# A change to a kernel

A Trainium2 kernel in Tile. Each change is traced through the code before it is run; then its result is given, and at the end why.

## The inputs

From the reference program:

~~~python
D_MODEL = 1024
BATCH = 1
SEQ = 512
DEPTH = 1
ML_HEADS = 4
ML_HEAD_DIM = 128
ML_WIDTH = ML_HEADS * ML_HEAD_DIM
ML_CHUNK = 128
CONV_WIDTH = 4
ATT_Q_HEADS = 8
ATT_KV_HEADS = 2
ATT_HEAD_DIM = 64
ATT_WIDTH = ATT_Q_HEADS * ATT_HEAD_DIM
ATT_KV_WIDTH = ATT_KV_HEADS * ATT_HEAD_DIM
WINDOW = 128
ROPE_THETA = 10000.0
D_MIX = ML_WIDTH + ATT_WIDTH
COL_SIZES = (2 * ML_WIDTH, ML_WIDTH, ML_WIDTH, ML_HEADS, ML_HEADS, ATT_WIDTH, ATT_KV_WIDTH, ATT_KV_WIDTH)
SPLIT_POINTS = tuple(sum(COL_SIZES[:i + 1]) for i in range(len(COL_SIZES) - 1))
D_IN_PROJ = sum(COL_SIZES)
N_GROUPS = 4
EXPERTS_PER_GROUP = 8
N_EXPERTS = N_GROUPS * EXPERTS_PER_GROUP
TOP_K_INNER = 2
D_EXPERT = 256
LN_EPS = 1e-5
ALPHA = (2.0 * DEPTH) ** 0.25
BETA = (8.0 * DEPTH) ** -0.25
kernel_name = "hymba_mlstm_swa_hiermoe_deepnorm"
~~~

## The kernel

This version passes the check below. Parts that the changes do not touch are left out, as marked.

~~~python
from itertools import chain
import numpy as np
import concourse.bass as bass
import concourse.tile as tile
from concourse import mybir
from concourse._compat import with_exitstack
from concourse.masks import make_identity
F32 = mybir.dt.float32
F32R = mybir.dt.float32r
BF16 = mybir.dt.bfloat16
F16 = mybir.dt.float16
I32 = mybir.dt.int32
U32 = mybir.dt.uint32
AF = mybir.ActivationFunctionType
OP = mybir.AluOpType
AX = mybir.AxisListType
ENG = mybir.EngineType
T = 512
DM = 1024
NCH = 4
P = 128
DIN = 2824
NE = 32
DE = 256
CAP = 64
NBLK = 48
ALPHA = 2.0 ** 0.25
EPS = 1e-5
BIG = 200000.0
SLOT = 1056
N0, NM, NR, NX = 12, 18, 10, 0
XPAIRS = 1
NV = 2
def ap_of(src, offset, dims):
    return bass.AP(tensor=src.tensor, offset=src.offset + offset, ap=dims)
@with_exitstack
def layer_kernel(ctx, tc, x, w_in, conv_w, conv_b, gate_bias, norm_w, sinks, w_out, ln1_w, ln1_b,
                 w_gr, b_gr, w_er, b_er, w_gate, w_up, w_down, ln2_w, ln2_b, cos_t, sin_t, out,
                 dbg=None):
    nc = tc.nc
    V, A, G, TE, SP = nc.vector, nc.scalar, nc.gpsimd, nc.tensor, nc.sync
    C = ctx.enter_context(tc.tile_pool(name="consts", bufs=1))
    W = ctx.enter_context(tc.tile_pool(name="small", bufs=2))
    PS = ctx.enter_context(tc.tile_pool(name="psum", bufs=1, space=bass.MemoryType.PSUM))
    DR = ctx.enter_context(tc.tile_pool(name="dram", bufs=1, space=bass.MemoryType.DRAM))
    ctx.enter_context(tc.manual_schedule(engines={ENG.SP}))
    pools = {}
    def open_pool(key, n, size, side):
        cm = tc.tile_pool(name=key, bufs=n, side=side, reuse_waits="tile")
        pools[key] = (cm, cm.__enter__(), size)
    def close_pool(key):
        pools.pop(key)[0].__exit__(None, None, None)
    def slot(name, dt=F32, pool="mix"):
        _, p_, n = pools[pool]
        return p_.tile([P, n], dt, tag="s", name=name)
    free = []
    def open_ring(key, n, side):
        open_pool(key, n, DM, side)
        free.extend([key] * n)
    def rslot(name):
        key = free.pop(0)
        return slot(name, pool=key)[:, :DM], key
    open_ring("ring0", N0, "left")
    open_pool("mix", NM, SLOT, "left")
    open_pool("wr", NR, SLOT, "left")
    open_pool("xt", 8, DM, "right")
    def bank(name, n=512, tag="m"):
        return PS.tile([P, n], F32, tag=tag, name=name, bufs={"m": 4, "t": 2, "pj": 2}[tag])
    def show(name, ap):
        if dbg is not None and name in dbg:
            SP.dma_start(dbg[name], ap)
    x2 = x.rearrange("b s d -> (b s) d")
    o2 = out.rearrange("b s d -> (b s) d")
    win = w_in[0]
    yd = DR.tile([2 * T, DM], F32, name="yd")
    COLS = [(2048, 264), (2312, 256), (2568, 256)] + [(256 * i, 256) for i in range(8)]
    raws = {}
    def load_w(i):
        c0, n = COLS[i]
        r = []
        for h in range(2):
            t = slot("wraw", pool="wr")[:, :4 * n].rearrange("p (j n) -> p j n", j=4)
            SP.dma_start(t, ap_of(win, h * 512 * DIN + c0, [[DIN, P], [P * DIN, 4], [1, n]]))
            r.append(t)
        raws[i] = r
    xc = []
    for c in range(NCH):
        t = slot("xc")[:, :DM]
        SP.dma_start(t, x2[c * P:(c + 1) * P])
        xc.append(t)
        if c == 0:
            load_w(0)
    ident = C.tile([P, P], F32, name="ident")
    make_identity(nc, ident)
    def bload(t, src, n):
        G.dma_start(t, ap_of(src, 0, [[0, P], [1, n]]))
        return t
    gbias = bload(C.tile([P, 8], F32, name="gbias"), gate_bias, 8)
    def par(*steps):
        steps = list(steps)
        while steps:
            for g in list(steps):
                if next(g, True):
                    steps.remove(g)
    def split(hi, lo, src, eng=V):
        A.activation(hi, src, AF.Copy)
        eng.tensor_tensor(lo, src, hi, op=OP.subtract)
    def mm3(o, lh, ll, rh, rl, start, stop):
        TE.matmul(o, lh, rh, start=start, stop=False)
        TE.matmul(o, ll, rh, start=False, stop=False)
        TE.matmul(o, lh, rl, start=False, stop=stop)
    def rsqrt(o, v, n):
        G.tensor_scalar(o, v, EPS, None, op0=OP.add)
        G.tensor_tensor(o, o, mhalf[:, 0:n], op=OP.pow)
    def ln_apply(xin, st, w, b, xo):
        mv = W.tile([P, 2], F32, name="lnmv")
        V.bn_aggr(mv, st)
        rs = W.tile([P, 1], F32, name="lnrs")
        rsqrt(rs, mv[:, 1:2], 1)
        for h in range(2):
            hs = slice(h * 512, (h + 1) * 512)
            V.scalar_tensor_tensor(xin[:, hs], xin[:, hs], mv[:, 0:1], w[:, hs], op0=OP.subtract,
                                   op1=OP.mult)
            V.scalar_tensor_tensor(xo[:, hs], xin[:, hs], rs, b[:, hs], op0=OP.mult, op1=OP.add)
    xh = [slot("xh", F32R, "xt").rearrange("p (j n) -> p j n", j=2) for _ in range(4)]
    xl = [slot("xl", F32R, "xt").rearrange("p (j n) -> p j n", j=2) for _ in range(4)]
    def x_t(c):
        for g in range(2):
            p_ = bank("xt", tag="t").rearrange("p (j n) -> p j n", j=4)
            for j in range(4):
                k = g * 4 + j
                TE.transpose(p_[:, j], xc[c][:, k * P:(k + 1) * P], ident)
            for h in range(2):
                q = g * 2 + h
                split(xh[q][:, :, c * P:(c + 1) * P], xl[q][:, :, c * P:(c + 1) * P],
                      p_[:, 2 * h:2 * h + 2])
    ws = {}
    def split_w(i):
        raw = raws.pop(i)
        n = COLS[i][1]
        r = []
        for h in range(2):
            hi = slot("wh", F32R, "wr")[:, :4 * n].rearrange("p (j n) -> p j n", j=4)
            lo = slot("wl", F32R, "wr")[:, :4 * n].rearrange("p (j n) -> p j n", j=4)
            split(hi, lo, raw[h])
            r.append((hi, lo))
        ws[i] = r
    def xs_mm(o, i, c):
        for j in range(8):
            hi, lo = ws[i][j // 4]
            cs = slice(c * P, (c + 1) * P)
            mm3(o, xh[j // 2][:, j % 2, cs], xl[j // 2][:, j % 2, cs], hi[:, j % 4], lo[:, j % 4],
                j == 0, j == 7)
    tq = {}
# ... lines 155 to 157 left out
    gates = C.tile([P, NCH, 8], F32, name="gates")
    def unit_att(i, c):
        n = COLS[i][1]
        off = [0, 264, 520][i]
        p_ = bank("pj", tag="pj")
        xs_mm(p_[:, :n], i, c)
        if i == 0:
            tq[c] = slot("tq")
            V.tensor_add(gates[:, c], p_[:, 0:8], gbias)
            A.copy(tq[c][:, 8:264], p_[:, 8:264])
        elif i == 1:
            A.copy(tq[c][:, off:off + n], p_[:, :n])
        else:
            A.copy(tq[c][:, off:648], p_[:, :648 - off])
            A.copy(av[:, c], p_[:, 648 - off:n])
    qk = [slot("qk")[:, :DM].rearrange("p (j n) -> p j n", j=2) for _ in range(4)]
    def qk_of(m):
        return qk[m // 2][:, m % 2]
    def unit_qk(m):
        i, half = 3 + m // 2, m % 2
        p_ = bank("pj", tag="pj")
        for j in range(8):
            hi, lo = ws[i][j // 4]
            a = hi[:, j % 4, half * P:(half + 1) * P]
            b = lo[:, j % 4, half * P:(half + 1) * P]
            mm3(p_, a, b, xh[j // 2][:, j % 2], xl[j // 2][:, j % 2], j == 0, j == 7)
        cv = slot("conv")
        acc, th = cv[:, 0:T], cv[:, T:2 * T]
        A.activation(acc, p_, AF.Identity, bias=cb[:, m:m + 1], scale=cw[:, 3, m:m + 1])
        for j in range(3):
            s = 3 - j
            V.scalar_tensor_tensor(acc[:, s:], p_[:, :T - s], cw[:, j, m:m + 1], acc[:, s:],
                                   op0=OP.mult, op1=OP.add)
        A.activation(th, acc, AF.Tanh, scale=0.5)
        V.scalar_tensor_tensor(qk_of(m), th, 1.0, acc, op0=OP.add, op1=OP.mult)
    va = [slot("va")[:, :2 * 516].rearrange("p (c h d) -> p c h d", c=2, h=4) for _ in range(2)]
    og = [slot("og")[:, :DM].rearrange("p (c n) -> p c n", c=2) for _ in range(2)]
    for t in va:
        V.memset(t[:, :, :, 128:129], 1.0)
    def unit_v(i, h):
        hf = i - 7
        p_ = bank("pj", tag="pj").rearrange("p (c n) -> p c n", c=2)
        for a in range(2):
            xs_mm(p_[:, a], i, 2 * h + a)
        A.copy(va[h][:, :, 2 * hf:2 * hf + 2, 0:128], p_.rearrange("p c (h d) -> p c h d", h=2))
    def unit_o(i, h):
        hf = i - 9
        hs = slice(hf * 256, (hf + 1) * 256)
        p_ = bank("pj", tag="pj").rearrange("p (c n) -> p c n", c=2)
        for a in range(2):
            xs_mm(p_[:, a], i, 2 * h + a)
        A.activation(og[h][:, :, hs], p_, AF.Tanh, scale=0.5)
        V.scalar_tensor_tensor(og[h][:, :, hs], og[h][:, :, hs], 1.0,
                               nw[:, None, hs].to_broadcast([P, 2, 256]), op0=OP.add, op1=OP.mult)
    kT = slot("kT")[:, :DM].rearrange("p (v n) -> p v n", v=2)
    attT = [slot("attT")[:, :DM].rearrange("p (c g n) -> p c g n", c=2, g=4) for _ in range(2)]
    rq, pr, den = {}, {}, {}
    def rope(c):
        s = slot("rope")
        rq[c] = s
        q4 = tq[c][:, 8:520].rearrange("p (h t d) -> p h t d", h=8, t=2)
        k4 = tq[c][:, 520:648].rearrange("p (h t d) -> p h t d", h=2, t=2)
        o4 = s[:, 0:512].rearrange("p (h t d) -> p h t d", h=8, t=2)
        rt = slot("rtmp")
        u4 = rt[:, 0:512].rearrange("p (h t d) -> p h t d", h=8, t=2)
        cs = cosd[:, c].rearrange("p (t d) -> p t d", t=2)
        sn = sind[:, c].rearrange("p (t d) -> p t d", t=2)
        G.tensor_mul(o4, q4, cs[:, None].to_broadcast([P, 8, 2, 32]))
        for t in range(2):
            G.tensor_mul(u4[:, :, t], q4[:, :, 1 - t], sn[:, None, t].to_broadcast([P, 8, 32]))
        G.tensor_add(o4, o4, u4)
        w4 = rt[:, 512:768].rearrange("p (a v t d) -> p a v t d", a=2, v=2, t=2)
        G.tensor_mul(w4[:, 0], k4, cs[:, None].to_broadcast([P, 2, 2, 32]))
        for t in range(2):
            G.tensor_mul(w4[:, 1, :, t], k4[:, :, 1 - t], sn[:, None, t].to_broadcast([P, 2, 32]))
        kr = s[:, 512:768].rearrange("p (v u d) -> p v u d", v=2, u=2)
        for u in range(2):
            G.tensor_add(kr[:, :, u], w4[:, 0].rearrange("p v t d -> p v (t d)"),
                         w4[:, 1].rearrange("p v t d -> p v (t d)"))
    def att_t(c):
        s = rq[c]
        p_ = bank("qt", tag="t").rearrange("p (j n) -> p j n", j=4)
        for j in range(4):
            TE.transpose(p_[:, j], s[:, j * P:(j + 1) * P], ident)
        A.copy(attT[c // 2][:, c % 2], p_)
        p2 = bank("kt", tag="t").rearrange("p (j n) -> p j n", j=4)
        for v in range(2):
            TE.transpose(p2[:, v], s[:, 512 + v * P:512 + (v + 1) * P], ident)
        A.copy(kT[:, :, c * P:(c + 1) * P], p2[:, 0:2])
    def att_s(c, v):
        if v == 0:
            pr[c] = slot("pr")[:, :DM].rearrange("p (h n) -> p h n", h=8)
            den[c] = W.tile([P, 5, 8], F32, name="den")
# ... lines 251 to 253 left out
        for a in range(2):
            for b in range(2):
                h = 4 * v + 2 * a + b
                rows = slice(64 * b, 64 * b + 64)
                o = pe[b][:, a] if c else pe[b][:, a, 1]
                TE.matmul(o, attT[c // 2][rows, c % 2, h // 2], kT[rows, v, k0:(c + 1) * P], start=True, stop=True)
        smv = sm.rearrange("p (a b) n -> p b a n", b=2)
        for b in range(2):
            if c:
                A.copy(smv[:, b], pe[b][:, :, 0])
            else:
                G.memset(smv[:, b], -1e30)
        for b in range(2):
# ... lines 267 to 282 left out
    def att_p(c, v):
        p_ = bank("pt", tag="t").rearrange("p (h n) -> p h n", h=4)
        for h in range(4):
            TE.transpose(p_[:, h], pr[c][:, 4 * v + h], ident)
        t = slot("pT")[:, :DM].rearrange("p (t h n) -> p t h n", t=2, h=4)
        pT[c, v] = t
        V.tensor_mul(t[:, 1], p_, triu[:, None].to_broadcast([P, 4, P]))
        if c:
            V.tensor_mul(t[:, 0], p_, kprev[:, None].to_broadcast([P, 4, P]))
    def att_o(c):
        p_ = bank("av")
        for t in ((0, 1) if c else (1,)):
            for v in range(2):
                TE.matmul(p_[64 * v:64 * v + 64], av[:, c - 1 + t, 64 * v:64 * v + 64],
                          pT[c, v][:, t].rearrange("p h n -> p (h n)"),
                          start=(t == 0 or c == 0), stop=(t == 1))
        A.copy(attT[c // 2][:, c % 2], p_.rearrange("p (g n) -> p g n", g=4))
    rows = slot("rows")
    lfp = rows[:, 768:896].rearrange("p (c h) -> p c h", c=NCH)
    ip = rows[:, 896:1024].rearrange("p (c h) -> p c h", c=NCH)
    V.memset(lfp, 0.0)
    V.memset(ip, 0.0)
    row = [rows[:, i * P:(i + 1) * P] for i in range(6)]
    mcol = C.tile([P, 4], F32, name="mcol")
    tok = C.tile([P, 4, NCH, 4], F32, name="tok")
    dec = C.tile([P, NCH, 4], F32, name="dec")
    V.memset(mcol, 0.0)
    def gates_lf():
        f = gates[:, :, 4:8]
        u = W.tile([P, NCH, 4], F32, name="glf")
        V.scalar_tensor_tensor(u, f, -1.0, f, op0=OP.mult, op1=OP.min)
        A.activation(u, u, AF.Exp)
        A.activation(u, u, AF.Ln, bias=1.0)
        V.scalar_tensor_tensor(lfp[:, :, 0:4], f, 0.0, u, op0=OP.min, op1=OP.subtract)
        V.tensor_copy(ip[:, :, 0:4], gates[:, :, 0:4])
    def gates_rows():
        l2 = lfp.rearrange("p c h -> p (c h)")
        p_ = bank("gr", tag="t")
# ... lines 321 to 334 left out
        V.tensor_tensor(ab, ab, cm, op=OP.add)
# ... lines 336 to 340 left out
    def gates_tok():
        p_ = bank("gt", tag="t").rearrange("p (q n) -> p q n", q=4)
        for q, r in enumerate((1, 3, 4, 5)):
            TE.transpose(p_[:, q], row[r], ident)
        V.tensor_copy(tok, p_.rearrange("p q (c h) -> p q c h", c=NCH)[:, :, :, 0:4])
        V.tensor_scalar(tok[:, 3], tok[:, 3], 0.25 * 128.0 ** -0.5, None, op0=OP.mult)
        p2 = bank("gd", tag="t")
        TE.matmul(p2[:, 0:P], mcol[:, 2:3].to_broadcast([P, P]), ident, start=True, stop=True)
        V.tensor_copy(dec, p2[:, 0:P].rearrange("p (c h) -> p c h", c=NCH)[:, :, 0:4])
    st = {}
    hml = {}
    def ml_w(c):
        p_ = bank("mw").rearrange("p (h n) -> p h n", h=4)
        TE.matmul(p_, identb, negm[:, None].to_broadcast([P, 4, P]), start=True, stop=False)
        for h in range(4):
            r = 32 * c + h
            TE.matmul(p_[:, h], ident[:, r:r + 1].to_broadcast([P, P]), row[2], start=False, stop=h == 3)
        st[c] = slot("st")[:, :DM].rearrange("p (t h n) -> p t h n", t=2, h=4)
        for h in range(4):
            A.activation(st[c][:, 0, h], p_[:, h], AF.Exp, bias=tok[:, 0, c, h:h + 1])
    def ml_s(c):
        p_ = bank("ms").rearrange("p (h n) -> p h n", h=4)
        cs = slice(c * P, (c + 1) * P)
# ... lines 364 to 373 left out
    def ml_n(c):
        cs = slice(c * P, (c + 1) * P)
# ... lines 376 to 380 left out
        sm = W.tile([P, 4, 4], F32, name="mls")
# ... lines 382 to 401 left out
        bs = W.tile([P, 4, 6], F32, name="mlb")
        mv = W.tile([P, 4, 2], F32, name="mlmv")
# ... lines 404 to 410 left out
    def ml_g(c):
        hc = hml[c // 2][:, c % 2].rearrange("p h d -> p (h d)")
        V.tensor_mul(hc, hc, og[c // 2][:, c % 2])
# ... lines 414 to 427 left out
    def part(e, i):
        src = (w_gate, w_up, w_down)[i // 2][0]
        a = src[e] if isinstance(e, int) else src[bass.ds(e, 1)].rearrange("o k n -> (o k) n")
        a = a.rearrange("(p j) n -> p j n", p=P)
        return a[:, i - 4] if i >= 4 else a[:, 4 * (i % 2):4 * (i % 2) + 4]
    def load_part(e, i):
        t, key = rslot("we")
        keys.append(key)
        if i < 4:
            t = t.rearrange("p (j n) -> p j n", j=4)
        SP.dma_start(t, part(e, i))
        return t
    keys = []
    def release(p, down):
        free.extend(keys[12 * p + 8:12 * p + 12] if down else keys[12 * p:12 * p + 8])
    loads = [(p, i, b) for p in range(16) for i in range(6) for b in range(2)]
    pairs = {p: ([], []) for p in range(16)}
    def prefetch(n):
        while loads and n > 0:
            p, i, b = loads.pop(0)
            pairs[p][b].append(load_part(2 * p + b, i))
            n -= 1
    def load_pair(es):
        r = ([], [])
        for i in range(6):
            for b in range(2):
                r[b].append(load_part(es[b], i))
        return r
    def need(i):
        if i not in raws:
            load_w(i)
        split_w(i)
# ... lines 460 to 467 left out
    identb = C.tile([P, P], BF16, name="identb")
    G.tensor_copy(identb, ident)
    onesb = C.tile([P, P], BF16, name="onesb")
    G.memset(onesb, 1.0)
    def tri(name, mult, op, dt=F32, val=1.0, fill=0.0):
        t = C.tile([P, P], F32, name=name) if dt == F32 else W.tile([P, P], F32, name="trif", bufs=1)
        G.memset(t, val)
        G.affine_select(t, t, pattern=[[mult, P]], compare_op=op, fill=fill, base=0,
                        channel_multiplier=-mult)
        if dt == F32:
            return t
        u = C.tile([P, P], dt, name=name)
        G.tensor_copy(u, t)
        return u
    sink = bload(C.tile([P, 8], F32, name="sink"), sinks, 8)
# ... lines 483 to 487 left out
    cw = C.tile([P, 4, 8], F32, name="cw")
    for j in range(4):
        G.dma_start(cw[:, j], ap_of(conv_w, j * DM, [[1, P], [P, 8]]))
    cb = C.tile([P, 8], F32, name="cb")
# ... lines 492 to 496 left out
    ntriu = C.tile([P, P], F32, name="ntriu")
    G.tensor_scalar(ntriu, triu, -1.0, None, op0=OP.mult)
    kprev = C.tile([P, P], F32, name="kprev")
# ... lines 500 to 502 left out
    rw = C.tile([P, 8, 36], F32, name="rw")
    G.dma_start(rw[:, :, 0:4], ap_of(w_gr, 0, [[4, P], [4 * P, 8], [1, 4]]))
    G.dma_start(rw[:, :, 4:36], ap_of(w_er, 0, [[32, P], [32 * P, 8], [1, 32]]))
    rb = C.tile([P, 36], F32, name="rb")
    G.dma_start(rb[:, 0:4], ap_of(b_gr, 0, [[0, P], [1, 4]]))
    G.dma_start(rb[:, 4:36], ap_of(b_er, 0, [[0, P], [1, 32]]))
    mhalf = C.tile([P, 4], F32, name="mhalf")
    G.memset(mhalf, -0.5)
    iot = C.tile([P, 2 * P], F32, name="iot")
    G.iota(iot, pattern=[[1, 2 * P]], base=0, channel_multiplier=0, allow_small_or_imprecise_dtypes=True)
    iot64 = C.tile([P, 7], F32, name="iot64")
    G.iota(iot64, pattern=[[64, 7]], base=64, channel_multiplier=0, allow_small_or_imprecise_dtypes=True)
    destc = C.tile([P, NCH, 2], F32, name="destc")
    G.iota(destc, pattern=[[P, NCH], [T, 2]], base=1, channel_multiplier=1,
           allow_small_or_imprecise_dtypes=True)
    zt = slot("zt")[:, :DM]
# ... lines 519 to 571 left out
    x1, x1h, x1l, amh, mlm, pys = [], [], [], {}, {}, {}
    def pair_of(d, c, name):
        if c // 2 not in d:
            d[c // 2] = [slot(name, F32R)[:, :DM].rearrange("p (c k n) -> p c k n", c=2, k=4)
                         for _ in range(2)]
        return [t[:, c % 2] for t in d[c // 2]]
    def att_split(c):
        hi, lo = pair_of(amh, c, "ams")
        split(hi, lo, attT[c // 2][:, c % 2])
    def ml_split(c):
        p_ = bank("mt", tag="t").rearrange("p (h n) -> p h n", h=4)
        for h in range(4):
            TE.transpose(p_[:, h], hml[c // 2][:, c % 2, h], ident)
        hi, lo = pair_of(mlm, c, "mls")
        split(hi, lo, p_)
    def out_mm(c, att, halves=(0, 1)):
        hi, lo = pair_of(amh if att else mlm, c, "")
        if att:
            pys[c] = [bank("py", tag="pj" if c == 2 else "m") for _ in range(2)]
        for h in halves:
            hs = slice(h * 512, (h + 1) * 512)
            for k in range(4):
                wh, wl = wos[4 * att + k]
                mm3(pys[c][h], hi[:, k], lo[:, k], wh[:, hs], wl[:, hs], bool(att) and k == 0,
                    not att and k == 3)
    def vec(name, src, t=None):
        t = slot(name)[:, :DM] if t is None else t
        SP.dma_start(t, ap_of(src, 0, [[0, P], [1, DM]]))
        return t
    ohs = C.tile([P, NCH, NE], BF16, name="ohs")
    rsc = slot("rsc")
    oh = rsc[:, 768:1024].rearrange("p (c k e) -> p c k e", c=NCH, k=2)
    rank = C.tile([P, NCH, 2], F32, name="rank")
    idf = C.tile([P, NCH, 2], F32, name="idf")
    cola = C.tile([P, NCH, 2], F32, name="cola")
    cwt = C.tile([P, NCH, 2], F32, name="cwt")
    gl8s = [C.tile([P, 8], F32, name=f"gl8{i}") for i in range(NCH)]
# ... lines 609 to 611 left out
    def norm_a(c, halves=(0, 1)):
        xc_ = x1[c]
        if c not in n1:
            n1[c] = (W.tile([P, 2, 6], F32, name="lnst"), W.tile([P, 4], F32, name="lnmv"))
        s6, mv = n1[c]
        for h in halves:
            hs = slice(h * 512, (h + 1) * 512)
            V.scalar_tensor_tensor(xc_[:, hs], xc_[:, hs], ALPHA, pys[c][h], op0=OP.mult, op1=OP.add)
            V.bn_stats(s6[:, h], xc_[:, hs])
        if 1 in halves:
            V.bn_aggr(mv[:, 0:2], s6)
            rsqrt(mv[:, 2:3], mv[:, 1:2], 1)
# ... lines 624 to 642 left out
    def x1_split(c):
        v = x1[c].rearrange("p (q j) -> p j q", j=8)
        x1h.append(slot("x1h", F32R)[:, :DM].rearrange("p (j q) -> p j q", j=8))
        x1l.append(slot("x1l", F32R)[:, :DM].rearrange("p (j q) -> p j q", j=8))
        split(x1h[c], x1l[c], v, G)
    xts = {}
    def route_t(c):
        xt = slot("x1T")[:, :DM].rearrange("p (j n) -> p j n", j=8)
        xts[c] = xt
        for g in range(2):
            p_ = bank("rt", tag="t").rearrange("p (j n) -> p j n", j=4)
            for j in range(4):
                k = 4 * g + j
                TE.transpose(p_[:, j], x1[c][:, k * P:(k + 1) * P], ident)
            A.copy(xt[:, 4 * g:4 * g + 4], p_)
    pls = {}
    def route_m(c):
        pls[c] = bank("lg")
        for j in range(8):
            TE.matmul(pls[c][:, 0:36], xts[c][:, j], rw[:, j], start=j == 0, stop=j == 7)
    rds = {}
    def route_d(c):
        lg = W.tile([P, 36], F32, name="lg", bufs=4)
# ... lines 666 to 670 left out
        gm = W.tile([P, 8], F32, name="gm", bufs=4)
        gi = W.tile([P, 8], U32, name="gi")
# ... lines 673 to 676 left out
        r = W.tile([P, 12], F32, name="rr", bufs=4)
        V.tensor_copy(r[:, 3:4], gi[:, 0:1])
        yield
        og_ = W.tile([P, 4], F32, name="ohg")
        V.tensor_scalar(og_, iot[:, 0:4], r[:, 3:4], -1e30, op0=OP.not_equal, op1=OP.mult)
        yield
        le = lg[:, 4:36].rearrange("p (g e) -> p g e", g=4)
        V.tensor_add(le, le, og_[:, :, None].to_broadcast([P, 4, 8]))
        yield
        ev = W.tile([P, 8], F32, name="ev", bufs=4)
        ix = W.tile([P, 8], U32, name="ix")
# ... lines 688 to 692 left out
        yield
        V.tensor_tensor(oh[:, c], iot[:, None, 0:NE].to_broadcast([P, 2, NE]),
                        idf[:, c, :, None].to_broadcast([P, 2, NE]), op=OP.is_equal)
        yield
        V.tensor_add(ohs[:, c], oh[:, c, 0], oh[:, c, 1])
        yield
        rds[c] = (r, gm, ev)
    def route_w(c):
        r, gm, ev = rds[c]
        V.tensor_scalar(r[:, 0:1], gm[:, 0:1], -1.0, None, op0=OP.mult)
        yield
        ex = W.tile([P, 4], F32, name="rex")
        A.activation(ex, gl8s[c][:, 0:4], AF.Exp, bias=r[:, 0:1], accum_out=r[:, 1:2])
        V.tensor_sub(r[:, 7:8], ev[:, 1:2], ev[:, 0:1])
        yield
        A.activation(r[:, 8:9], r[:, 7:8], AF.Exp)
        V.reciprocal(r[:, 2:3], r[:, 1:2])
        yield
        V.tensor_scalar(r[:, 9:10], r[:, 8:9], 1.0, None, op0=OP.add)
        yield
        V.reciprocal(r[:, 9:10], r[:, 9:10])
        yield
        V.tensor_mul(cwt[:, c, 0:1], r[:, 9:10], r[:, 2:3])
        yield
        V.tensor_mul(r[:, 10:11], r[:, 8:9], r[:, 9:10])
        yield
        V.tensor_mul(cwt[:, c, 1:2], r[:, 10:11], r[:, 2:3])
        yield
    def route_r(c):
# ... lines 722 to 725 left out
        t2 = W.tile([P, 2, NE], F32, name="rkt")
        V.tensor_mul(t2, oh[:, c], pk[:, None, 0:NE].to_broadcast([P, 2, NE]))
        yield
        V.tensor_reduce(rank[:, c], t2, axis=AX.X, op=OP.add)
        yield
        V.scalar_tensor_tensor(cola[:, c], idf[:, c], float(CAP), rank[:, c], op0=OP.mult, op1=OP.add)
        yield
        u = W.tile([P, 2], F32, name="over")
        V.tensor_scalar(u, rank[:, c], CAP - 0.5, BIG, op0=OP.is_gt, op1=OP.mult)
        yield
        V.tensor_add(cola[:, c], cola[:, c], u)
        yield
    def hot_tiles():
        return (slot("oh")[:, :DM].rearrange("p (c s) -> p c s", c=NCH),
                slot("ohr", F32R)[:, :DM].rearrange("p (c s) -> p c s", c=NCH))
    def hot(ts, c, col):
        V.tensor_scalar(ts[0][:, c], iot, col[:, 0:1], None, op0=OP.is_equal)
        yield
        V.scalar_tensor_tensor(ts[1][:, c], iot, col[:, 1:2], ts[0][:, c], op0=OP.is_equal, op1=OP.add)
        yield
    def pick(p_, j2, o, c, g, n=2):
        for s, w in enumerate((x1h, x1l)):
            TE.matmul(p_[:, j2, 0:P * n], w[c][:, 2 * g + j2], o[:, c, 0:P * n], start=c == 0 and s == 0 and j2 == 0,
                      stop=c == NCH - 1 and s == 1 and j2 == 1)
    def pick_out(xs, p_, g, n=2):
        d = xs[g // 2][:, 2 * (g % 2):2 * (g % 2) + 2, 0:P * n]
        if g % 2:
            V.tensor_copy(d, p_[:, :, 0:P * n])
        else:
            A.copy(d, p_[:, :, 0:P * n])
    def xs_tiles():
        return [slot("xs")[:, :DM].rearrange("p (j n) -> p j n", j=4) for _ in range(2)]
    def hots(p):
        ts, steps = hots_of(p)
        par(steps)
        return ts[1]
    def hots_of(p):
        ts = hot_tiles()
        def steps():
            t = W.tile([P, 8], F32, name="pcol")
            V.tensor_scalar(t, cola.rearrange("p c k -> p (c k)") if p < 16 else q[:, 6], -float(P * p),
                            None, op0=OP.add)
            yield
            for c in range(NCH):
                yield from hot(ts, c, t[:, 2 * c:2 * c + 2])
        return ts, steps()
    def pairs_x(o, n):
        xs = xs_tiles()
        for g in range(4):
            p_ = bank("xp", tag="t").rearrange("p (j n) -> p j n", j=2)
            for j in range(2):
                for c in range(NCH):
                    pick(p_, j, o, c, g, n)
            pick_out(xs, p_, g, n)
        return xs
    oh0 = None
    def first_hot(c):
        nonlocal oh0
        if c == 0:
            oh0 = hot_tiles()
        return hot(oh0, c, cola[:, c])
    xp0 = []
    def first_pick(c):
        if c == 0:
            xp0.extend(bank("xp", tag=t).rearrange("p (j n) -> p j n", j=2) for t in ("pj", "pj", "m", "m"))
        for g in range(4):
            for j in range(2):
                pick(xp0[g], j, oh0[1], c, g)
    NP = 16 + XPAIRS
    def pair_gu(xs, b, wa, wb):
        pg = bank("pg")
        for u in range(2):
            for j in range(8):
                for ab, w in enumerate((wa, wb)):
                    TE.matmul(pg[64 * ab:64 * ab + 64, 256 * u:256 * u + 256],
                              xs[j // 4][:, j % 4, P * b + 64 * ab:P * b + 64 * ab + 64], w[2 * u + j // 4][:, j % 4],
                              start=j == 0, stop=j == 7)
        return pg
    def pair_h(pg, h=None):
        h = slot("hid")[:, 0:DE] if h is None else h
        A.activation(h, pg[:, 0:256], AF.Silu)
        V.tensor_mul(h, h, pg[:, 256:512])
        return h
    def dn_mm(h, wt, ht=None):
        ph = bank("ph", tag="t")[:, 0:256].rearrange("p (j n) -> p j n", j=2)
        hv = h.rearrange("p (q j) -> p j q", j=2)
        for j in range(2):
            TE.transpose(ph[:, j], hv[:, j], ident)
        ht = (slot("ht")[:, 0:256] if ht is None else ht).rearrange("p (j n) -> p j n", j=2)
        V.tensor_copy(ht, ph)
        py = [bank("yo"), bank("yo")]
        for j in range(2):
            for ab in range(2):
                w = wt(ab, 4 + j)
                for u in range(2):
                    TE.matmul(py[u][64 * ab:64 * ab + 64], ht[:, j, 64 * ab:64 * ab + 64],
                              w[:, 512 * u:512 * u + 512], start=j == 0, stop=j == 1)
        return py
    def put(ys, si):
        G.indirect_dma_start(out=yd[:, :], out_offset=bass.IndirectOffsetOnAxis(ap=si, axis=0),
                             in_=ys, in_offset=None, bounds_check=2 * T - 1, oob_is_err=False)
    def scaled(py, cs, ys=None):
        ys = slot("ys")[:, :DM] if ys is None else ys
        A.activation(ys[:, 0:512], py[0], AF.Copy, scale=cs)
        V.tensor_scalar(ys[:, 512:1024], py[1], cs, None, op0=OP.mult)
        return ys
    def finish(py, si, cs, ys=None):
        put(scaled(py, cs, ys), si)
    def held(*w):
        return lambda ab, i: w[ab][i]
    def pair_dn(h, wa, wb, si, cs):
        finish(dn_mm(h, held(wa, wb)), si, cs)
    q = C.tile([P, 7, 8], F32, name="slq")
    rk8 = rank.rearrange("p c k -> p (c k)")
    id8 = idf.rearrange("p c k -> p (c k)")
    idxs = C.tile([P, NBLK // 2], I32, name="idxs")
    eid = C.tile([1, 16], I32, name="eid")
    more = C.tile([1, 2], I32, name="more")
    xcn = C.tile([NE, 10], F32, name="xcn")
    xi = C.tile([P, NE], F32, name="xi")
    xb = C.tile([P, NE], F32, name="xb")
    tv = C.tile([P, 2, NBLK // 2], F32, name="tv")
    cws = C.tile([P, NBLK // 2], F32, name="cws")
    tabs = []
    def slots_a():
        pn = bank("cnt")
        for c in range(NCH):
            TE.matmul(pn[0:NE, 0:1], ohs[:, c], onesb[:, 0:1], start=c == 0, stop=c == NCH - 1)
        V.tensor_copy(xcn[:, 8:9], pn[0:NE, 0:1])
        yield
        V.tensor_scalar(xcn[:, 0:7], iot64[0:NE], xcn[:, 8:9], None, op0=OP.is_lt)
        yield
        V.tensor_reduce(xcn[:, 9:10], xcn[:, 0:7], axis=AX.X, op=OP.add)
        yield
    def slots_b():
        ohr = slot("ohrk")[:, 0:512].rearrange("p (a e) -> p a e", a=8)
        ohb = slot("ohbk")[:, 0:768].rearrange("p (a t e) -> p a t e", a=8, t=2)
        c8 = cwt.rearrange("p c k -> p (c k)")
        tabs.extend((ohr, ohb))
        px = bank("xcum")
        xcb = xcn[:, 9:10].to_broadcast([NE, P])
        TE.matmul(px[:, 0:NE], xcb, triu[0:NE, 0:NE], start=True, stop=True)
        V.tensor_copy(xi, px[:, 0:NE])
        yield
        TE.matmul(px[:, 64:64 + NE], xcb, ident[0:NE, 0:NE], start=True, stop=True)
        V.tensor_sub(xb, xi, px[:, 64:64 + NE])
        yield
        o8 = oh.rearrange("p c k e -> p (c k) e")
        tmp = rsc[:, 0:256].rearrange("p (a e) -> p a e", a=8)
        V.tensor_mul(tmp, o8, xb[:, None].to_broadcast([P, 8, NE]))
        yield
        V.tensor_reduce(q[:, 0], tmp, axis=AX.X, op=OP.add)
        yield
        V.tensor_tensor(tmp[:, :, 0:7], rk8[:, :, None].to_broadcast([P, 8, 7]),
                        iot64[:, None].to_broadcast([P, 8, 7]), op=OP.is_ge)
        yield
        V.tensor_reduce(q[:, 1], tmp[:, :, 0:7], axis=AX.X, op=OP.add)
        yield
        V.scalar_tensor_tensor(q[:, 2], q[:, 1], -64.0, rk8, op0=OP.mult, op1=OP.add)
        yield
        V.scalar_tensor_tensor(q[:, 3], q[:, 1], 31.0, q[:, 0], op0=OP.add, op1=OP.add)
        yield
        V.tensor_sub(q[:, 3], q[:, 3], id8)
        yield
        V.tensor_scalar(q[:, 4], q[:, 1], 0.0, None, op0=OP.is_gt)
        yield
        V.tensor_mul(q[:, 3], q[:, 3], q[:, 4])
        yield
        V.tensor_add(q[:, 3], q[:, 3], id8)
        yield
        V.scalar_tensor_tensor(q[:, 6], q[:, 3], float(CAP), q[:, 2], op0=OP.mult, op1=OP.add)
        yield
        V.tensor_tensor(ohr, iot[:, None, 0:CAP].to_broadcast([P, 8, CAP]),
                        q[:, 2, :, None].to_broadcast([P, 8, CAP]), op=OP.is_equal)
        yield
        d8 = destc.rearrange("p c k -> p (c k)")
        for i in range(8):
            for t, w in enumerate((d8, c8)):
                V.tensor_scalar(ohb[:, i, t], iot[:, 0:NBLK], q[:, 3, i:i + 1], w[:, i:i + 1],
                                op0=OP.is_equal, op1=OP.mult)
                yield
    def slots_c():
        ohr, ohb = tabs
        pt = bank("slot")
        for i in range(8):
            TE.matmul(pt[0:CAP, 0:2 * NBLK], ohr[:, i], ohb[:, i].rearrange("p t e -> p (t e)"),
                      start=i == 0, stop=i == 7)
        pv = pt[0:CAP, 0:2 * NBLK].rearrange("p (t a b) -> p t b a", t=2, b=2)
        for h in range(2):
            V.tensor_copy(tv[64 * h:64 * h + 64, 0], pv[:, 0, h])
            V.tensor_copy(cws[64 * h:64 * h + 64], pv[:, 1, h])
        V.tensor_scalar(tv[:, 1], tv[:, 0], 0.0, BIG, op0=OP.is_equal, op1=OP.mult)
        V.scalar_tensor_tensor(tv[:, 1], tv[:, 0], -1.0, tv[:, 1], op0=OP.add, op1=OP.add)
        V.tensor_copy(idxs, tv[:, 1])
        ecm = rsc[0:1, 256:768].rearrange("p (a e) -> p a e", a=16)
        V.tensor_tensor(ecm, xi[0:1, None].to_broadcast([1, 16, NE]),
                        iot[0:1, 0:16, None].to_broadcast([1, 16, NE]), op=OP.is_le)
        ef = C.tile([1, 20], F32, name="ef")
        V.tensor_reduce(ef[:, 0:16], ecm, axis=AX.X, op=OP.add)
        V.tensor_scalar(eid, ef[:, 0:16], float(NE - 1), None, op0=OP.min)
        V.tensor_scalar(ef[:, 16:17], xi[0:1, NE - 1:NE], 0.5, 0.25, op0=OP.mult, op1=OP.add)
        V.tensor_copy(more[:, 0:1], ef[:, 16:17])
        V.tensor_scalar(more[:, 1:2], xi[0:1, NE - 1:NE], 2.0 * XPAIRS + 0.5, None, op0=OP.is_gt)
    close_pool("xt")
    open_pool("wo", 8, DM, "right")
    for kt in range(4, 8):
        load_wo(kt)
    for kt in range(4):
        load_wo(kt)
    for c in range(NCH):
        att_split(c)
        ml_g(c)
    for c in range(NCH):
        x1.append(slot("x1")[:, :DM])
        G.tensor_copy(x1[c][:, 0:1], attT[1][:, 1, 0, 0:1])
        SP.dma_start(x1[c], x2[c * P:(c + 1) * P])
    l1w, l1b = vec("l1w", ln1_w), vec("l1b", ln1_b)
    free.extend(["mix"] * NX)
    prefetch(NX)
    for h in range(2):
        show(f"att{h}", attT[h].rearrange("p c g n -> p (c g n)"))
        show(f"hml{h}", hml[h].rearrange("p c h d -> p (c h d)"))
    for c in range(3):
        out_mm(c, 1)
    ml_split(0)
    ml_split(1)
    out_mm(0, 0)
    ml_split(2)
    norm_a(0)
    par(norm_b(0))
    out_mm(1, 0)
    ml_split(3)
    out_mm(3, 1)
    norm_a(1)
    par(norm_b(1))
    close_pool("wr")
    open_ring("ring1", NR, "left")
    prefetch(NR)
    xs = xs_tiles()
    with tc.manual_schedule(engines={ENG.PE, ENG.DVE, ENG.Pool}):
# ... lines 966 to 969 left out
        norm_a(2)
        par(norm_b(2), route_d(0))
        route_t(1)
        out_mm(3, 0, (0,))
        x1_split(1)
        route_m(1)
        norm_a(3, (0,))
        par(route_d(1), chain(route_r(0), first_hot(0)))
        out_mm(3, 0, (1,))
        norm_a(3, (1,))
        route_t(2)
        route_m(2)
        par(norm_b(3))
        x1_split(2)
        first_pick(0)
        route_t(3)
        par(route_d(2), chain(route_r(1), first_hot(1)))
        route_m(3)
        x1_split(3)
        par(route_r(2))
        par(route_d(3), first_hot(2))
        first_pick(1)
        first_pick(2)
        par(route_r(3))
        par(first_hot(3))
        first_pick(3)
        for g in range(4):
            pick_out(xs, xp0[g], g)
        par(slots_a())
        pg = pair_gu(xs, 0, *pairs[0])
        hn, steps = hots_of(2)
        hn = hn[1]
        par(slots_b(), *[route_w(c) for c in range(NCH)], steps)
        hs01 = [pair_h(pg)]
        hs01.append(pair_h(pair_gu(xs, 1, *pairs[1])))
        slots_c()
    close_pool("wo")
    open_ring("ring2", 8, "right")
    prefetch(8)
    for n, t in (("idxs", idxs), ("eid", eid), ("cwt", cwt), ("idf", idf), ("rank", rank)):
        show(n, t)
    tok16 = C.tile([P, 4], F32, name="tok16")
    V.tensor_scalar(tok16[:, 0:1], tv[:, 0, 16:17], T + 0.5, -float(T), op0=OP.is_gt, op1=OP.mult)
    V.scalar_tensor_tensor(tok16[:, 0:1], tv[:, 0, 16:17], -1.0, tok16[:, 0:1], op0=OP.add, op1=OP.add)
    V.tensor_scalar(tok16[:, 1:2], tok16[:, 0:1], -2.0 * P, None, op0=OP.add)
    ys01 = [scaled(dn_mm(hs01[p], held(*pairs[p])), cws[:, p:p + 1]) for p in range(2)]
    xs = pairs_x(hn, 2)
    for d in range(2):
        for p in range(2):
            release(p, d > 0)
    prefetch(24)
    hn = hots(4)
    for p in range(2):
        put(ys01[p], idxs[:, p:p + 1])
    prev = None
    for p in range(2, 16):
# ... lines 1026 to 1028 left out
        if p + 2 < 16:
            while loads and free:
                prefetch(1)
        elif p == 14:
            pairs[16] = load_pair([SP.value_load(eid[0:1, k:k + 1], min_val=0, max_val=NE - 1)
                                   for k in range(2)])
        wa, wb = pairs.pop(p)
        h = pair_h(pair_gu(xs, p % 2, wa, wb))
        if p % 2:
            xs = pairs_x(hn, min(2, NP - p - 1))
            if p + 3 < NP:
                hn = hots(p + 3)
        if prev:
            pair_dn(*prev)
# ... lines 1043 to 1046 left out
    def tail_loads(after0=None):
        ya = []
        for c in range(NCH):
            ya.append([rslot("ya")[0] for _ in range(2)])
            for k in range(2):
                SP.dma_start(ya[c][k], yd[k * T + c * P:k * T + (c + 1) * P])
            if c == 0 and after0:
                after0()
        return ya
    def tail(ya):
        xa = []
        for c in range(NCH):
            z = rslot("xa")[0]
            xa.append(z)
            v = z.rearrange("p (q j) -> p j q", j=8)
            G.tensor_add(v, x1h[c].bitcast(F32), x1l[c].bitcast(F32))
            for h in range(2):
                hs = slice(h * 512, (h + 1) * 512)
                p_ = bank("zc")
                for s, t in enumerate((yh, yl)):
                    TE.matmul(p_, oh2[:, c * P:(c + 1) * P], t[:, hs], start=s == 0, stop=s == 1)
                V.scalar_tensor_tensor(z[:, hs], z[:, hs], ALPHA, p_, op0=OP.mult, op1=OP.add)
        for c in range(NCH):
            z = xa[c]
            s6 = W.tile([P, 2, 6], F32, name="lnst")
# ... lines 1072 to 1077 left out
            mv = W.tile([P, 4], F32, name="lnmv")
# ... lines 1079 to 1084 left out
                V.tensor_mul(z[:, hs], z[:, hs], l2[0][:, hs])
                G.tensor_add(z[:, hs], z[:, hs], l2[1][:, hs])
            SP.dma_start(o2[c * P:(c + 1) * P], z)
    l2 = []
    def load_l2():
        l2.extend(vec("l2", w, rslot("l2")[0]) for w in (ln2_w, ln2_b))
    ya = tail_loads(load_l2)
    wa, wb = pairs.pop(16)
    py = dn_mm(pair_h(pair_gu(xs, 0, wa, wb)), held(wa, wb))
    oh2 = slot("oh2", F32R)[:, 0:T]
    for i in range(2):
        V.tensor_scalar(oh2[:, 256 * i:256 * i + 256], iot, tok16[:, i:i + 1], None, op0=OP.is_equal)
    yh, yl = slot("yh", F32R)[:, :DM], slot("yl", F32R)[:, :DM]
    for u in range(2):
        us = slice(512 * u, 512 * u + 512)
        A.activation(yh[:, us], py[u], AF.Copy, scale=cws[:, 16:17])
        V.scalar_tensor_tensor(yl[:, us], py[u], cws[:, 16:17], yh[:, us], op0=OP.mult, op1=OP.subtract)
    tail(ya)
    dcol = C.tile([P, 8], F32, name="dcol")
    def dyn_pair(it):
        ig = W.tile([P, 1], I32, name="dig")
        V.tensor_copy(ig, idxs[:, bass.ds(it + 16, 1)])
        cs = W.tile([P, 1], F32, name="dcs")
        V.tensor_copy(cs, cws[:, bass.ds(it + 16, 1)])
        V.tensor_scalar(dcol, dcol, -float(P), None, op0=OP.add)
        es = [SP.value_load(eid[0:1, bass.ds(it * 2 + i, 1)], min_val=0, max_val=NE - 1)
              for i in range(2)]
        ts = hot_tiles()
        for c in range(NCH):
            par(hot(ts, c, dcol[:, 2 * c:2 * c + 2]))
        xd = pairs_x(ts[1], 1)
        wd = [ts[0].rearrange("p c s -> p (c s)"), slot("wd")[:, :DM]]
        def dload(ab, i):
            w = wd[ab]
            SP.dma_start(w.rearrange("p (j n) -> p j n", j=4) if i < 4 else w, part(es[ab], i))
            return w
        pg = bank("pg")
        for u in range(2):
            for g in range(2):
                for ab in range(2):
                    w = dload(ab, 2 * u + g).rearrange("p (j n) -> p j n", j=4)
                    for j in range(4):
                        TE.matmul(pg[64 * ab:64 * ab + 64, 256 * u:256 * u + 256],
                                  xd[g][:, j, 64 * ab:64 * ab + 64], w[:, j], start=g + j == 0,
                                  stop=g + j == 4)
        t = slot("hdyn")
        h = pair_h(pg, t[:, 0:DE])
        finish(dn_mm(h, dload, t[:, DE:2 * DE]), ig, cs, xd[0].rearrange("p j n -> p (j n)"))
    free.extend(["ring0"] * N0 + ["ring1"] * NR + ["ring2"] * 8)
    nmore = nc.values_load(more[0:1, 1:2], min_val=0, max_val=1)
    with tc.For_i(0, nmore, 1):
        V.tensor_scalar(dcol, q[:, 6], -float(P * (NP - 1)), None, op0=OP.add)
        nx = nc.values_load(more[0:1, 0:1], min_val=0, max_val=8)
        with tc.For_i(XPAIRS, nx, 1) as it:
            dyn_pair(it)
        tail(tail_loads())
    close_pool("ring2")
    close_pool("ring1")
    close_pool("mix")
    close_pool("ring0")
_INS = ["x", "w_in", "conv_w", "conv_b", "mlstm_gate_bias", "mlstm_norm_w", "attn_sinks", "w_out",
        "ln1_w", "ln1_b", "w_group_router", "b_group_router", "w_expert_router", "b_expert_router",
        "w_exp_gate", "w_exp_up", "w_exp_down", "ln2_w", "ln2_b"]
def rope_tables():
    half = 32
    inv = (np.float32(10000.0) ** (-np.arange(half, dtype=np.float32) / np.float32(half))).astype(np.float32)
    ang = np.arange(T, dtype=np.float32)[:, None] * inv[None, :]
    c, s = np.cos(ang).astype(np.float32), np.sin(ang).astype(np.float32)
    return (np.ascontiguousarray(np.concatenate([c, c], 1)),
            np.ascontiguousarray(np.concatenate([-s, s], 1)))
def kernel(**inputs):
# ... lines 1156 to 1161 left out
    for name, a in named:
        arrays[f"in_{name}"] = a
        args.append(nc.dram_tensor(f"in_{name}", a.shape, mybir.dt.from_np(a.dtype),
                                   kind="ExternalInput").ap())
    args.append(nc.dram_tensor("out_0", (1, T, DM), F32, kind="ExternalOutput").ap())
    with tile.TileContext(nc) as tc:
        layer_kernel(tc, *args)
    r = run_bass_kernel_spmd(nc, [arrays], core_ids=[0])
    return r.results[0]["out_0"]
~~~

## The check

Each version is built for the chip and then run in the instruction-level simulator with its race detector on. The run must end, and the outputs must be finite and agree with the reference within bounds. A version can fail by a data race, a semaphore race, a deadlock, NaN or inf, wrong values, a read of memory that it has not written, or a refusal by the build. The simulator fills memory that was never written with NaN and refuses most reads of bytes that still belong to an earlier tile. Tile gives a tile its slot at its first write; tiles of one tag take their slots in the order in which the code first writes them, while other ready work may be reordered; a deadlock over slots is found when the kernel is built. The race detector takes semaphore waits and drains, with what follows from them, as order. Queue order serves between TensorE's matmuls and transposes, except in the row-tile case below; on another engine it does not order a compute instruction's write after an earlier compute instruction's read, whatever the distance. It also counts as data races, when nothing orders them, two engines on one PSUM bank and 32-partition quadrant, reads included; two matmuls from different row tiles of one tiling mode into one bank and quadrant; and two Pool instructions in which different Q7 cores both read or both write the same 16 partitions, the cores being counted from each operand's start partition. A wait on an engine's compute instruction covers its earlier compute instructions. Most reads of SBUF or PSUM bytes last written under another tensor's name are refused, padding included.

## Change 1, to the kernel above

~~~diff
--- before.py
+++ after.py
@@ -28,7 +28,8 @@
 EPS = 1e-5
 BIG = 200000.0
 SLOT = 1056
-N0, NM, NR, NX = 12, 18, 10, 0
+N0, NM, NF, NR = 11, 13, 5, 10
+FRONT = {"xc", "rows", "kT", "zt", "conv", "og", "st", "x1", "rsc"}
 XPAIRS = 1
 NV = 2
 def ap_of(src, offset, dims):
@@ -50,19 +51,20 @@
         pools[key] = (cm, cm.__enter__(), size)
     def close_pool(key):
         pools.pop(key)[0].__exit__(None, None, None)
-    def slot(name, dt=F32, pool="mix"):
-        _, p_, n = pools[pool]
+    def slot(name, dt=F32, pool=None):
+        _, p_, n = pools[pool or ("front" if name in FRONT else "mix")]
         return p_.tile([P, n], dt, tag="s", name=name)
     free = []
     def open_ring(key, n, side):
         open_pool(key, n, DM, side)
         free.extend([key] * n)
-    def rslot(name):
+    def rslot(name, dt=F32):
         key = free.pop(0)
-        return slot(name, pool=key)[:, :DM], key
+        return slot(name, dt, key)[:, :DM], key
     open_ring("ring0", N0, "left")
     open_pool("mix", NM, SLOT, "left")
     open_pool("wr", NR, SLOT, "left")
+    open_pool("front", NF, SLOT, "right")
     open_pool("xt", 8, DM, "right")
     def bank(name, n=512, tag="m"):
         return PS.tile([P, n], F32, tag=tag, name=name, bufs={"m": 4, "t": 2, "pj": 2}[tag])
@@ -170,11 +172,13 @@
         else:
             A.copy(tq[c][:, off:648], p_[:, :648 - off])
             A.copy(av[:, c], p_[:, 648 - off:n])
-    qk = [slot("qk")[:, :DM].rearrange("p (j n) -> p j n", j=2) for _ in range(4)]
+    qk = []
     def qk_of(m):
         return qk[m // 2][:, m % 2]
     def unit_qk(m):
         i, half = 3 + m // 2, m % 2
+        if not half:
+            qk.append(slot("qk")[:, :DM].rearrange("p (j n) -> p j n", j=2))
         p_ = bank("pj", tag="pj")
         for j in range(8):
             hi, lo = ws[i][j // 4]
@@ -190,18 +194,20 @@
                                    op0=OP.mult, op1=OP.add)
         A.activation(th, acc, AF.Tanh, scale=0.5)
         V.scalar_tensor_tensor(qk_of(m), th, 1.0, acc, op0=OP.add, op1=OP.mult)
-    va = [slot("va")[:, :2 * 516].rearrange("p (c h d) -> p c h d", c=2, h=4) for _ in range(2)]
-    og = [slot("og")[:, :DM].rearrange("p (c n) -> p c n", c=2) for _ in range(2)]
-    for t in va:
-        V.memset(t[:, :, :, 128:129], 1.0)
+    va, og = [], []
     def unit_v(i, h):
         hf = i - 7
+        if not hf:
+            va.append(slot("va")[:, :2 * 516].rearrange("p (c h d) -> p c h d", c=2, h=4))
+            V.memset(va[h][:, :, :, 128:129], 1.0)
         p_ = bank("pj", tag="pj").rearrange("p (c n) -> p c n", c=2)
         for a in range(2):
             xs_mm(p_[:, a], i, 2 * h + a)
         A.copy(va[h][:, :, 2 * hf:2 * hf + 2, 0:128], p_.rearrange("p c (h d) -> p c h d", h=2))
     def unit_o(i, h):
         hf = i - 9
+        if not hf:
+            og.append(slot("og")[:, :DM].rearrange("p (c n) -> p c n", c=2))
         hs = slice(hf * 256, (hf + 1) * 256)
         p_ = bank("pj", tag="pj").rearrange("p (c n) -> p c n", c=2)
         for a in range(2):
@@ -210,7 +216,7 @@
         V.scalar_tensor_tensor(og[h][:, :, hs], og[h][:, :, hs], 1.0,
                                nw[:, None, hs].to_broadcast([P, 2, 256]), op0=OP.add, op1=OP.mult)
     kT = slot("kT")[:, :DM].rearrange("p (v n) -> p v n", v=2)
-    attT = [slot("attT")[:, :DM].rearrange("p (c g n) -> p c g n", c=2, g=4) for _ in range(2)]
+    attT = []
     rq, pr, den = {}, {}, {}
     def rope(c):
         s = slot("rope")
@@ -236,6 +242,8 @@
                          w4[:, 1].rearrange("p v t d -> p v (t d)"))
     def att_t(c):
         s = rq[c]
+        if c % 2 == 0:
+            attT.append(slot("attT")[:, :DM].rearrange("p (c g n) -> p c g n", c=2, g=4))
         p_ = bank("qt", tag="t").rearrange("p (j n) -> p j n", j=4)
         for j in range(4):
             TE.transpose(p_[:, j], s[:, j * P:(j + 1) * P], ident)
@@ -736,12 +744,11 @@
         V.tensor_add(cola[:, c], cola[:, c], u)
         yield
     def hot_tiles():
-        return (slot("oh")[:, :DM].rearrange("p (c s) -> p c s", c=NCH),
-                slot("ohr", F32R)[:, :DM].rearrange("p (c s) -> p c s", c=NCH))
-    def hot(ts, c, col):
-        V.tensor_scalar(ts[0][:, c], iot, col[:, 0:1], None, op0=OP.is_equal)
-        yield
-        V.scalar_tensor_tensor(ts[1][:, c], iot, col[:, 1:2], ts[0][:, c], op0=OP.is_equal, op1=OP.add)
+        return slot("ohr", F32R)[:, :DM].rearrange("p (c s) -> p c s", c=NCH)
+    def hot(o, c, col):
+        V.tensor_scalar(o[:, c], iot, col[:, 0:1], None, op0=OP.is_equal)
+        yield
+        V.scalar_tensor_tensor(o[:, c], iot, col[:, 1:2], o[:, c].bitcast(F32), op0=OP.is_equal, op1=OP.add)
         yield
     def pick(p_, j2, o, c, g, n=2):
         for s, w in enumerate((x1h, x1l)):
@@ -756,9 +763,9 @@
     def xs_tiles():
         return [slot("xs")[:, :DM].rearrange("p (j n) -> p j n", j=4) for _ in range(2)]
     def hots(p):
-        ts, steps = hots_of(p)
+        o, steps = hots_of(p)
         par(steps)
-        return ts[1]
+        return o
     def hots_of(p):
         ts = hot_tiles()
         def steps():
@@ -790,7 +797,7 @@
             xp0.extend(bank("xp", tag=t).rearrange("p (j n) -> p j n", j=2) for t in ("pj", "pj", "m", "m"))
         for g in range(4):
             for j in range(2):
-                pick(xp0[g], j, oh0[1], c, g)
+                pick(xp0[g], j, oh0, c, g)
     NP = 16 + XPAIRS
     def pair_gu(xs, b, wa, wb):
         pg = bank("pg")
@@ -801,17 +808,17 @@
                               xs[j // 4][:, j % 4, P * b + 64 * ab:P * b + 64 * ab + 64], w[2 * u + j // 4][:, j % 4],
                               start=j == 0, stop=j == 7)
         return pg
-    def pair_h(pg, h=None):
-        h = slot("hid")[:, 0:DE] if h is None else h
+    def pair_h(pg):
+        h = W.tile([P, DE], F32, name="hid")
         A.activation(h, pg[:, 0:256], AF.Silu)
         V.tensor_mul(h, h, pg[:, 256:512])
         return h
-    def dn_mm(h, wt, ht=None):
+    def dn_mm(h, wt):
         ph = bank("ph", tag="t")[:, 0:256].rearrange("p (j n) -> p j n", j=2)
         hv = h.rearrange("p (q j) -> p j q", j=2)
         for j in range(2):
             TE.transpose(ph[:, j], hv[:, j], ident)
-        ht = (slot("ht")[:, 0:256] if ht is None else ht).rearrange("p (j n) -> p j n", j=2)
+        ht = W.tile([P, DE], F32, name="ht").rearrange("p (j n) -> p j n", j=2)
         V.tensor_copy(ht, ph)
         py = [bank("yo"), bank("yo")]
         for j in range(2):
@@ -940,8 +947,6 @@
         G.tensor_copy(x1[c][:, 0:1], attT[1][:, 1, 0, 0:1])
         SP.dma_start(x1[c], x2[c * P:(c + 1) * P])
     l1w, l1b = vec("l1w", ln1_w), vec("l1b", ln1_b)
-    free.extend(["mix"] * NX)
-    prefetch(NX)
     for h in range(2):
         show(f"att{h}", attT[h].rearrange("p c g n -> p (c g n)"))
         show(f"hml{h}", hml[h].rearrange("p c h d -> p (c h d)"))
@@ -998,14 +1003,14 @@
         par(slots_a())
         pg = pair_gu(xs, 0, *pairs[0])
         hn, steps = hots_of(2)
-        hn = hn[1]
         par(slots_b(), *[route_w(c) for c in range(NCH)], steps)
         hs01 = [pair_h(pg)]
         hs01.append(pair_h(pair_gu(xs, 1, *pairs[1])))
         slots_c()
     close_pool("wo")
-    open_ring("ring2", 8, "right")
-    prefetch(8)
+    close_pool("front")
+    open_ring("ring2", 8 + NF, "right")
+    prefetch(8 + NF)
     for n, t in (("idxs", idxs), ("eid", eid), ("cwt", cwt), ("idf", idf), ("rank", rank)):
         show(n, t)
     tok16 = C.tile([P, 4], F32, name="tok16")
@@ -1091,10 +1096,10 @@
     ya = tail_loads(load_l2)
     wa, wb = pairs.pop(16)
     py = dn_mm(pair_h(pair_gu(xs, 0, wa, wb)), held(wa, wb))
-    oh2 = slot("oh2", F32R)[:, 0:T]
+    oh2 = rslot("oh2", F32R)[0][:, 0:T]
     for i in range(2):
         V.tensor_scalar(oh2[:, 256 * i:256 * i + 256], iot, tok16[:, i:i + 1], None, op0=OP.is_equal)
-    yh, yl = slot("yh", F32R)[:, :DM], slot("yl", F32R)[:, :DM]
+    yh, yl = rslot("yh", F32R)[0], rslot("yl", F32R)[0]
     for u in range(2):
         us = slice(512 * u, 512 * u + 512)
         A.activation(yh[:, us], py[u], AF.Copy, scale=cws[:, 16:17])
@@ -1109,11 +1114,11 @@
         V.tensor_scalar(dcol, dcol, -float(P), None, op0=OP.add)
         es = [SP.value_load(eid[0:1, bass.ds(it * 2 + i, 1)], min_val=0, max_val=NE - 1)
               for i in range(2)]
-        ts = hot_tiles()
+        o = hot_tiles()
         for c in range(NCH):
-            par(hot(ts, c, dcol[:, 2 * c:2 * c + 2]))
-        xd = pairs_x(ts[1], 1)
-        wd = [ts[0].rearrange("p c s -> p (c s)"), slot("wd")[:, :DM]]
+            par(hot(o, c, dcol[:, 2 * c:2 * c + 2]))
+        xd = pairs_x(o, 1)
+        wd = [rslot("wd")[0] for _ in range(2)]
         def dload(ab, i):
             w = wd[ab]
             SP.dma_start(w.rearrange("p (j n) -> p j n", j=4) if i < 4 else w, part(es[ab], i))
@@ -1127,10 +1132,8 @@
                         TE.matmul(pg[64 * ab:64 * ab + 64, 256 * u:256 * u + 256],
                                   xd[g][:, j, 64 * ab:64 * ab + 64], w[:, j], start=g + j == 0,
                                   stop=g + j == 4)
-        t = slot("hdyn")
-        h = pair_h(pg, t[:, 0:DE])
-        finish(dn_mm(h, dload, t[:, DE:2 * DE]), ig, cs, xd[0].rearrange("p j n -> p (j n)"))
-    free.extend(["ring0"] * N0 + ["ring1"] * NR + ["ring2"] * 8)
+        finish(dn_mm(pair_h(pg), dload), ig, cs, xd[0].rearrange("p j n -> p (j n)"))
+    free.extend(["ring0"] * N0 + ["ring1"] * NR + ["ring2"] * (8 + NF))
     nmore = nc.values_load(more[0:1, 1:2], min_val=0, max_val=1)
     with tc.For_i(0, nmore, 1):
         V.tensor_scalar(dcol, q[:, 6], -float(P * (NP - 1)), None, op0=OP.add)
~~~

### Trace

1. The diff, hunk by hunk.
 - Constants: N0 12→11, NM 18→13, new NF 5, NX gone, FRONT names added.
 - `slot` picks "front" or "mix" by name. `rslot` takes a dtype. A "front" pool opens on the right below "xt".
 - `qk`, `va`, `og`, `attT` become lists filled at first use.
 - `hot_tiles` returns one F32R tile, and `hot` works in place through `bitcast(F32)`.
 - `hid` and `ht` move to pool W (256 F32, two buffers each).
 - The NX prefetch is dropped, "front" closes after "wo", and ring2 grows to 13.
 - `oh2`, `yh`, `yl` and dyn `wd` move to ring slots. `hdyn` is gone. The refilled `free` list has 8+NF ring2 entries.

2. Space, in bytes per partition.
 - Before: ring0 49152 + mix 18·4224 = 76032 + wr 42240 + xt 32768 = 200192.
 - After: 45056 + 54912 + 42240 + front 21120 + 32768 = 196096.
 - W grows by 2·1024 for `hid` and 2·1024 for `ht`, 4096 in all, so the sum is again exactly 200192.
 - Later, ring2 needs 13·4096 = 53248 and replaces wo plus front, 32768 + 21120 = 53888. It fits.
 - On the right side xt closes, wo opens on front, wo closes, front closes: stack order holds.

3. Lazy lists. `if not half: qk.append` runs for m = 0, 2, 4, 6. `va` and `og` append at i = 7 and i = 9 for each h, and `attT` at c = 0 and 2. Indices agree if units run in rising order; the calls are in left-out lines. Slots come at the first write, so moving the `slot()` call itself orders nothing new. The ones column is still set by `V.memset(va[h][:, :, :, 128:129], 1.0)`, disjoint from the copies into columns 0:128.

4. Front, 5 slots. Can it lock? xc×4 and `rows` fill it first.
 - `zt`, `conv` and `kT` wait for xc tiles, whose printed reads are the transposes in `x_t`. Those need `ident` and xt/PSUM space, and Pool is not in manual order there.
 - Long-lived next: `rows`, `kT`, two `og`, which is 4. One slot remains for each `conv` or `st` in turn, and each is consumed without a later front tile.
 - The last group is x1×4 and `rsc`, exactly 5. `og` ends in `ml_g` and `rows` with the mLSTM work, ahead of the x1 writes. `rsc` holds `oh`, `tmp` and `ecm` to the end of `slots_c`, which precedes `close_pool("front")`. Closed.

5. Mix, 13 slots, before the manual section. ams 4, l1w and l1b 2, mls 4, hml 2 make 12 (attT is done by then). The earlier attention and mLSTM live set depends on left-out call order and is not guessed. What shows is qk 4, va 2, attT 2 and transients.

6. Mix in the manual section, where PE, DVE and Pool cannot overtake. Is there a point needing 14?
 - At entry mls(2,3) 2 and l1w/l1b 2 remain; `out_mm(3, 1)` ended ams.
 - After x1_split(0) and (1): 4 + 4, plus one x1T, plus `oh0` from `first_hot(0)`: at most 10.
 - `out_mm(3, 0, (1,))` frees mls, and `norm_b(3)` ends the l1 pair.
 - After x1_split(3): x1h/x1l 8, `oh0` 1. `pick_out` adds xs 2: 11.
 - `first_pick(3)` ends `oh0`. Then `hots_of(2)` 1, `ohrk` 1, `ohbk` 1: 8+2+3 = 13. Exactly full, and `oh0` was released by PE work already issued. The old second `oh` tile is gone. `hid` is in W. No lock.

7. Mix later. ys01 2, xs 2, `hots(4)` 1 with the x1 splits 8: 13, and `put` then frees ys. In the loop: 8 fixed and 5 rotating among xs, ohr and ys, each waiting only on earlier consumers. Dyn: 8 + ohr + xs 2 = 11.

8. In-place `hot`. The first instruction writes `o[:, c]` as F32R 0/1. The second reads `iot` and `o[:, c].bitcast(F32)` and writes the same elements. Two SBUF tensor inputs both start at partition 0. Both are 4-byte, and input and output match element for element; the overlap hazard that the Trainium skill's VectorE page describes is for a single-source op in a 2-port mode with shifted overlap, not this. Both instructions write the data as F32R for the matmuls. Tile orders the pair as a RAW on one tile. Values are exact.

9. `hid`, two buffers. hs01 holds 2 until both `dn_mm`. In the loop, h(p) and the deferred h(p−1) make 2, and h(p+1) waits for dn(p−1), issued earlier. `ht` ends in the same `dn_mm`. Closed.

10. Ring loads. The ring0 prefetch call is left out; with N0 labels it gives 11, ring1 gives 10 (21 loads in all, indices 0..20). `pair_gu` for pairs 0 and 1 needs 0..7 and 12..19: covered. `prefetch(13)` reaches 33, so `dn_mm` of pair 1 (20..23) is loaded. Its release slice `keys[20:24]` exists. 24 labels come back and `prefetch(24)` reaches 57. SP waits there only on earlier compute. Total labels are 34, against 30 before.

11. End of the labels. The tail pops ya 8, l2 2, oh2/yh/yl 3, xa 4 = 17; before it popped 14. With 4 more labels and 3 more pops the margin grows by 1 under the same releases. `IndexError` at `free.pop(0)` does not follow.

12. The refill `free.extend(["ring0"] * N0 + ...)` ignores that l2, oh2, yh and yl still live in ring slots for the second `tail`. Can ring0 lock? If release runs as gu(p) then dn(p−1), the labels trace oh2, yh and yl to ring0, and l2 to ring2. If 5 labels are left over (one ring0, four ring1), the dyn pops are these and ring0: wd takes two, ya takes three ring1 and five ring0, xa takes four ring0. On that count ring0 wants 3 + 5 + 4 = 12 of 11.

13. Is that a cycle? On that count the eight ya loads fit (8 of 11), and xa[0..2] fill ring0. xa[3] waits. The second loop for c = 0 needs xa[0], ya[0], l2 and W tiles, none of which needs xa[3]; outside SP no engine is in manual order, and ready work may pass. Its store `SP.dma_start(o2[...], z)` follows the ya loads on SP, and frees xa[0]. So it is delay, not a cycle.

14. New operands: `rslot("oh2", F32R)` gives DM columns, and 0:T is fully written before the matmul. yh and yl are written in both halves. `wd` is written by `dload` before each matmul set, with WAR order from Tile. `xd[0]` as ys is fully written by `scaled`. No new engine/memory pairing is illegal.

15. Weighing. Nothing printed fails. The riskiest accesses are `ohbk` in a 13-slot mix at exactly 13, closed by `first_pick(3)` preceding `hots_of(2)`, and the second tail on ring0, closed by the c = 0 store. Residual risk is a slot deadlock from the left-out call order. The forecast is a pass.

Verdict before the run: it passes the check (chance of passing: 72 in 100).

### Result

The version passed the check.

## Why change 1 passed

A near version deadlocked:

~~~text
DeadlockException: Deadlock detected!
Tile ohr_5196 (needed by I-5161, BassTileLoopBlock from kernel.py::1141) is waiting for a slot of tag 's' of pool 'mix' (bufs=13); only 11 of that tag's slots are held (by oh2_4994, x1h_2496, x1h_2557, x1h_2648, x1h_2725, x1l_2497, x1l_2558, x1l_2649, x1l_2726, yh_4997, yl_4998), but this control-flow block can't start until as many are free as its body uses.
If the tiles on a line above must be live at the same time, raise bufs= for their tag or give some of them another tag.
  line 1170, in kernel: with tile.TileContext(nc) as tc:
~~~

From that version to this one:

~~~diff
--- before.py
+++ after.py
@@ -59,7 +59,7 @@
         open_pool(key, n, DM, side)
         free.extend([key] * n)
-    def rslot(name):
+    def rslot(name, dt=F32):
         key = free.pop(0)
-        return slot(name, pool=key)[:, :DM], key
+        return slot(name, dt, key)[:, :DM], key
     open_ring("ring0", N0, "left")
     open_pool("mix", NM, SLOT, "left")
@@ -1097,8 +1097,8 @@
     wa, wb = pairs.pop(16)
     py = dn_mm(pair_h(pair_gu(xs, 0, wa, wb)), held(wa, wb))
-    oh2 = slot("oh2", F32R)[:, 0:T]
+    oh2 = rslot("oh2", F32R)[0][:, 0:T]
     for i in range(2):
         V.tensor_scalar(oh2[:, 256 * i:256 * i + 256], iot, tok16[:, i:i + 1], None, op0=OP.is_equal)
-    yh, yl = slot("yh", F32R)[:, :DM], slot("yl", F32R)[:, :DM]
+    yh, yl = rslot("yh", F32R)[0], rslot("yl", F32R)[0]
     for u in range(2):
         us = slice(512 * u, 512 * u + 512)
@@ -1119,5 +1119,5 @@
             par(hot(o, c, dcol[:, 2 * c:2 * c + 2]))
         xd = pairs_x(o, 1)
-        wd = [slot("wd")[:, :DM] for _ in range(2)]
+        wd = [rslot("wd")[0] for _ in range(2)]
         def dload(ab, i):
             w = wd[ab]
~~~

The place is the loop block of line 1141, which by the hunk numbers is the inner loop `with tc.For_i(XPAIRS, nx, 1) as it:` around `dyn_pair(it)`; "mix" has only 13 slots. The eight `x1h`/`x1l` tiles stay held there because `tail` inside `with tc.For_i(0, nmore, 1):` reads them again. The message states the deciding rule: the block "can't start until as many are free as its body uses". In the near version `oh2`, `yh` and `yl` also came from `slot(...)`, and the same `tail` reads them, so 11 were held and 2 were free. Its body takes from mix one `ohr`, two `xs` and two `wd`, five tiles, and no slot could come free before the block began.

The passing version writes `oh2 = rslot("oh2", F32R)[0][:, 0:T]`, `yh, yl = rslot("yh", F32R)[0], rslot("yl", F32R)[0]` and `wd = [rslot("wd")[0] for _ in range(2)]`. Mix then holds 8, with 5 free for 3 tiles. Moving only `wd` would leave 11 + 3 = 14 of 13; moving only `oh2`, `yh` and `yl` would give 8 + 5 = 13. Neither is run. The `dt` argument of `rslot` is what lets the F32R tiles take ring slots. In the kernel before the change 18 slots gave the room.

On a chip. No chip run of this version is shown, and a pass in the simulator leaves that open.

The trace in hindsight. Step 7's "Dyn: 8 + ohr + xs 2 = 11" is the deciding count and recounts; step 11 has the moved tiles in the rings. No step names the danger of `oh2`, `yh` and `yl` beside the eight in mix, and step 15 ranks `ohbk` and the second tail as riskiest instead. Step 13 reasons about waits inside the outer loop's body and never applies the message's start condition to ring0. Step 12's labels rest on left-out release lines; the pass settles that no deadlock follows, not that "12 of 11" was the count. Steps 3, 5, 6, 10 and 11 also lean on left-out lines. Recounted: 196096 + 4096 = 200192.

To carry over. When a change shrinks a pool that a Tile loop body also uses, add the tiles held across the loop to the further slots of that tag that its body uses, and compare with `bufs` before the block starts.
